# A change to a kernel

A Trainium2 kernel in raw Bass. Each change is traced through the code before it is run; then its result is given, and at the end why.

## The inputs

From the reference program:

~~~python
D_MODEL = 1024
BATCH = 1
SEQ = 128
DEPTH = 2
DEC_BATCH = 1
DEC_SEQ = 1024
PAST_LEN = 128
GRID_W = 64
N_MIXERS = 2
N_HYENA = (DEPTH + 1) // 2
N_SSD = DEPTH // 2
RMS_EPS = 1e-6
HY_SHORT_W = 3
HY_EMB = 33
HY_BANDS = (HY_EMB - 1) // 2
HY_HIDDEN = 64
HY_SHORT_DECAY_FRAC = 0.3
HY_LONG_DECAY_FRAC = 1.5
HY_DECAY_TARGET = 1e-2
HY_MAX_DECAY = math.log(HY_DECAY_TARGET) / HY_SHORT_DECAY_FRAC
HY_MIN_DECAY = math.log(HY_DECAY_TARGET) / HY_LONG_DECAY_FRAC
SSD_D_INNER = 2 * D_MODEL
SSD_HEAD_DIM = 64
SSD_HEADS = SSD_D_INNER // SSD_HEAD_DIM
SSD_GROUPS = 4
SSD_STATE = 128
SSD_CONV_W = 5
SSD_CHUNK = 128
SSD_XBC = SSD_D_INNER + 2 * SSD_GROUPS * SSD_STATE
SSD_IN = SSD_D_INNER + SSD_XBC + 2 * SSD_HEADS
N_EXPERTS = 16
EXPERT_FF = 1024
EC_FACTOR = 2
kernel_name = 'hybrid_hyena_ssd_expert_choice_dit_step'
~~~

The reference program's inputs, by name, type and shape:

~~~text
x_prompt: float32 [1, 128, 1024]
x_sample: float32 [1, 1024, 1024]
state_ssd: float32 [1, 1, 2, 32, 64, 128]
c: float32 [1, 1024]
c_ctx: float32 [1024]
norm_g: float32 [2, 2, 1024]
ada_w: float32 [2, 1024, 6144]
ada_b: float32 [2, 6144]
hy_in_w: float32 [1, 1024, 3072]
hy_in_b: float32 [1, 3072]
hy_short_w: float32 [1, 3, 3072]
hy_short_b: float32 [1, 3072]
hy_f_w1: float32 [1, 33, 64]
hy_f_b1: float32 [1, 64]
hy_f_w2: float32 [1, 64, 64]
hy_f_b2: float32 [1, 64]
hy_f_w3: float32 [1, 64, 2048]
hy_f_freq: float32 [1, 64]
hy_f_bias: float32 [1, 1024]
hy_out_w: float32 [1, 1024, 1024]
ssd_in_w: float32 [1, 1024, 5184]
ssd_conv_w: float32 [1, 5, 3072]
ssd_conv_b: float32 [1, 3072]
ssd_dt_bias: float32 [1, 2, 32]
ssd_A_log: float32 [1, 2, 32]
ssd_D: float32 [1, 32]
ssd_norm_g: float32 [1, 2048]
ssd_out_w: float32 [1, 2048, 1024]
moe_router: float32 [2, 1024, 16]
moe_w_gate: float32 [2, 16, 1024, 1024]
moe_w_up: float32 [2, 16, 1024, 1024]
moe_w_down: float32 [2, 16, 1024, 1024]
final_norm_g: float32 [1024]
~~~

## The kernel

This version passes the check below. Parts that the changes do not touch are left out, as marked.

~~~python
from contextlib import ExitStack
import numpy as np
import concourse.bass as bass
from concourse import mybir
F32 = mybir.dt.float32
F32R = mybir.dt.float32r
U32 = mybir.dt.uint32
ALU = mybir.AluOpType
ACT = mybir.ActivationFunctionType
AX = mybir.AxisListType
P = 128
D = 1024
KD = D // P
TILES = 9
CTX_ROWS = 128
LAT = 1024
TOK = CTX_ROWS + LAT
CTX, LATENT = 0, 1
EPS = 1e-6
HALF = 512
HY_HID = 64
HY_EMB = 33
NFFT = 2 * LAT
HEADS = 32
# ... lines 25 to 33 left out
GAPPED = TOK + 2
# ... lines 35 to 46 left out
class Chain:
    def __init__(self, eng, sem, base=0):
        self.eng, self.sem, self.base, self.n = eng, sem, base, 0
# ... lines 50 to 53 left out
    def link(self, ins):
        self.eng.wait_ge(self.sem, self.step(ins))
class Mem:
    def __init__(self, nc, ctx, prefix=""):
        self.nc, self.ctx, self.prefix, self.sems = nc, ctx, prefix, []
        ctx.callback(self.clear)
# ... lines 60 to 62 left out
    def sb(self, name, shape, dt=F32):
        return self.ctx.enter_context(self.nc.sbuf_tensor(self.prefix + name, shape, dt))
    def psum(self, name="banks"):
        return self.ctx.enter_context(self.nc.psum_tensor(self.prefix + name, [P, 8, HALF], F32))
    def sem(self, name):
        sem = self.nc.alloc_semaphore(name=self.prefix + name)
        self.sems.append(sem)
        return sem
ADA_SLOTS = 4
ADA_K = KD // ADA_SLOTS
FRONT_PIECES = 4
F_ROW = 16
COND_PAD = 32
class Modulation:
    def __init__(self, io, keep, ring, rows, s_in, s_acc):
        self.keep, self.ring, self.rows, self.s_in, self.s_acc = keep, ring, rows, s_in, s_acc
        self.ada = io["ada_w"].rearrange("l (u k p) n -> p l u k n", p=P, u=ADA_SLOTS)
    def load(self, sp, n):
        layer, at = n // 12, n % 12 * HALF
# ... lines 82 to 85 left out
    def product(self, pe, n, out):
        for u in range(ADA_SLOTS):
            pe.wait_ge(self.s_in[u], 16 * (n + 1))
            for k in range(ADA_K):
                for j in range(4):
                    ins = pe.matmul(out[32 * j:32 * j + 32, :], self.keep["cond_t"][:, u * ADA_K + k, :],
                                    self.ring[:, u, k, j * P:(j + 1) * P],
                                    start=(u == 0 and k == 0), stop=(u == ADA_SLOTS - 1 and k == ADA_K - 1))
            ins.then_inc(self.s_acc, 1)
# ... lines 95 to 98 left out
def phase_front(nc, io, keep):
    mod = keep["modulation"]
    rows = mod.rows
    with ExitStack() as ctx:
        m = Mem(nc, ctx, "front_")
        RING = 3
# ... lines 105 to 116 stand in the diff
        s_stage = m.sem("stage_in")
        s_rows0 = m.sem("rows_zero")
        s_bias = m.sem("bias_in")
        s_pad = m.sem("cond_padding_zero")
        s_ct = m.sem("cond_transposed")
        s_silu = m.sem("cond_ready")
        s_row = m.sem("piece_in_rows")
# ... lines 124 to 126 left out
        s_done = m.sem("params_kept")
# ... lines 128 to 134 left out
        s_xn = m.sem("scaled")
        s_xt = m.sem("x_transposed")
        s_ea = m.sem("evicted_act")
        s_ed = m.sem("evicted_dve")
# ... lines 139 to 145 stand in the diff
        def args(t, k):
            c = CTX if t == 0 else LATENT
            return keep["gain1"][:, 0, c, k:k + 1], keep["shift1"][:, 0, c, k:k + 1]
        with nc.Block() as block:
            @block.sync
            def _(sp):
                sp.dma_start(cond_rows[0:8, :], io["c_ctx"].rearrange("(k p) -> k p", p=P)).then_inc(s_c, 16)
                sp.dma_start(cond_rows[8:16, :], io["c"][0].rearrange("(k p) -> k p", p=P)).then_inc(s_c, 16)
                filt.load(sp)
                mod.load(sp, 0)
                for n in range(1, FRONT_PIECES):
                    mod.load(sp, n)
                for t in range(TILES):
# ... lines 159 to 161 left out
                    sp.dma_start(xr[:, b, :], src(t)).then_inc(s_x[b], 16)
# ... lines 163 to 170 left out
            def _(pool):
                for n, name in enumerate(("hy_f_b1", "hy_f_b2", "hy_f_freq")):
                    for half in range(2):
                        pool.dma_start(stage[F_ROW + n:F_ROW + n + 1, 3, half * HY_HID:(half + 1) * HY_HID], io[name]
# ... lines 175 to 179 left out
            def _(act):
# ... lines 181 to 190 left out
                    act.wait_ge(s_sq, t + 1)
                    act.activation(st[:, b, 1:2], st[:, b, 0:1], ACT.Sqrt, bias=keep["eps"][:, 0:1], scale=1.0 / D
                                   ).then_inc(s_rt, 1)
                def tile_evict(t):
# ... lines 195 to 210 stand in the diff
                    act.activation(cond_t[:, :, c], pb[:, 0, 8 * c:8 * c + 8], ACT.Silu).then_inc(s_silu, 1)
                act.wait_ge(s_rows0, 1)
                for layer in range(2):
                    for c in range(2):
# ... lines 215 to 221 stand in the diff
                        tile_stats(t + 1)
                    if 1 <= t <= TILES:
# ... lines 224 to 250 stand in the diff
                        pe.wait_ge(s_ea, 4 * (t - 1))
                        pe.wait_ge(s_ed, 4 * (t - 1))
                    for k in range(KD):
                        ins = pe.transpose(pb[:, 2 * (t % 2) + k // 4, (k % 4) * P:(k % 4 + 1) * P],
# ... lines 255 to 257 left out
            def _(dve):
# ... lines 259 to 261 left out
                ch.link(dve.memset(keep["eps"][:, :], EPS))
                dve.memset(st[:, :, :], 0.0).then_inc(s_pad, 1)
                def piece(n):
                    mod.finished(dve, n)
                    dve.tensor_tensor(rows[:, n, :], pb[:, PIECE_BANK[n], 0:P], rows[:, n, :], ALU.add).then_inc(s_row, 1)
                def tile_position(t):
                    b = t % RING
                    if 0 < t < TILES:
                        dve.wait_ge(s_x[b], 16 * (t // RING + 1))
                        dve.wait_ge(s_pos[t % 2], 16 * ((t + 1) // 2))
                        dve.tensor_tensor(xr[:, b, :], xr[:, b, :], pos[:, t % 2, :], ALU.add).then_inc(s_add, 1)
                def tile_scale(t):
# ... lines 274 to 276 left out
                    dve.wait_ge(s_rc, t + 1)
                    if t >= 2:
                        dve.wait_ge(s_xt, t - 1)
# ... lines 280 to 318 stand in the diff
                    if t >= 3:
# ... lines 320 to 325 stand in the diff
    if scale is not None:
        gains = keep["prm"][:, 3, layer * KD + ks.start:layer * KD + ks.stop]
        dve.scalar_tensor_tensor(keep["gain1"][:, layer, c, ks].rearrange("p (n j) -> p n j", j=4), scale, 1.0,
                                 gains.rearrange("p (n j) -> p n j", j=4), ALU.add, ALU.mult).then_inc(s_gain, 1)
def phase_norm(nc, io, keep, layer):
    x_rows = io["x_dram"].rearrange("(t p) d -> t p d", p=P)
    with ExitStack() as ctx:
# ... lines 333 to 337 left out
        hf = m.sb("h", [P, 2, KD, P])
        st = m.sb("stats", [P, 2, 3])
        pb = m.psum()
# ... lines 341 to 348 left out
        s_hi = m.sem("leading_ready")
        s_lo = m.sem("trailing_ready")
        h_hi, h_lo = keep["h_parts"]
# ... lines 352 to 354 left out
        with nc.Block() as block:
# ... lines 356 to 364 left out
            def _(act):
# ... lines 366 to 376 left out
                def tile_evict(t):
                    act.wait_ge(s_tr, t + 1)
                    if t >= 2:
                        act.wait_ge(s_lo, t - 1)
# ... lines 381 to 384 left out
                def tile_lead(t):
                    act.wait_ge(s_ea, 4 * t + 4)
                    act.wait_ge(s_ed, 4 * t + 4)
                    act.activation(h_hi[:, :, t * P:(t + 1) * P], hf[:, t % 2, :, :], ACT.Copy).then_inc(s_hi, 1)
# ... lines 389 to 408 left out
            def _(dve):
# ... lines 410 to 417 left out
                def tile_evict(t):
                    dve.wait_ge(s_tr, t + 1)
                    if t >= 2:
                        dve.wait_ge(s_lo, t - 1)
# ... lines 422 to 425 left out
                def tile_rest(t):
                    dve.wait_ge(s_hi, t + 1)
                    dve.tensor_tensor(h_lo[:, :, t * P:(t + 1) * P], hf[:, t % 2, :, :],
                                      h_hi[:, :, t * P:(t + 1) * P].bitcast(F32), ALU.subtract).then_inc(s_lo, 1)
# ... lines 430 to 438 left out
def hyena_weights(sp, io, keep, q):
    win = io["hy_in_w"][0].rearrange("(k p) (s j c) -> p k s j c", p=P, s=3, c=P)
    sp.dma_start(keep["hy_w"][:, q % 3, :, :], win[:, :, HY_PARTS[q % 3], q // 3, :]).then_inc(keep["s_hy_w"][q % 3], 16)
def phase_hyena_in(nc, io, keep):
    mod = keep["modulation"]
    rows = mod.rows
# ... lines 445 to 451 stand in the diff
        out = work[:, 0:3 * GAPPED].rearrange("p (n c) -> p n c", n=3)
# ... lines 453 to 460 stand in the diff
        s_mid = m.sem("mid_tap")
        s_cv = m.sem("convolved")
        s_dve = m.sem("dve")
# ... lines 464 to 468 left out
        s_row = m.sem("piece_in_rows")
# ... lines 470 to 473 left out
        prm = keep["prm"]
        x0_dram, u_dram = io["x0_dram"], io["u_dram"]
        LAST_BLOCK = HY_TILES // 3 - 1
        LAST = 2 * 12 - FRONT_PIECES
        FIRST_1 = 12 - FRONT_PIECES
# ... lines 479 to 491 left out
        with nc.Block() as block:
            @block.sync
            def _(sp):
# ... lines 495 to 497 left out
                def vectors(layer):
                    at = 12 * layer
                    sp.wait_ge(s_row, 12 * (layer + 1) - FRONT_PIECES)
# ... lines 501 to 505 left out
                for q in range(HY_TILES):
                    if q + 3 < HY_TILES:
                        sp.wait_ge(s_lo, q + 1)
                        hyena_weights(sp, io, keep, q + 3)
                    if q + 1 < LAST:
                        mod.load(sp, q + 1 + FRONT_PIECES)
# ... lines 512 to 515 left out
                mod.finished(sp, 23)
# ... lines 517 to 519 left out
                store_x0(sp, LAST_BLOCK, keep["s_last_stored"])
                sp.wait_ge(s_ur, HY_TILES)
                store_u(sp, LAST_BLOCK, keep["s_last_stored"])
            @block.tensor
# ... lines 524 to 529 stand in the diff
                    product3(pe, lambda piece: pb[:, bank(q) + piece, 0:THIRD],
                             (split[:, q % 2, 0, :, :], split[:, q % 2, 1, :, :]), lambda w_, k: w_[:, k, :],
                             keep["h_parts"], third).then_inc(s_mm, 1)
                def turn_piece(q):
# ... lines 534 to 558 left out
            def _(act):
                def evict(q):
                    blk, n = q // 3, q % 3
                    if q < LAST:
                        act.wait_ge(s_row, q + 1)
                    else:
                        act.wait_ge(s_mm, q + 1)
# ... lines 566 to 572 left out
                    act.activation(pad[:, pd, THIRD + 3:GAPPED + 1].rearrange("p (a c) -> p a c", c=THIRD),
                                   pb[:, bank(q) + 1:bank(q) + 3, 0:THIRD], ACT.Identity, bias=bias).then_inc(s_ev, 1)
                    act.wait_ge(s_ev, q + 1)
                    act.activation(mid[:, pd, :], pad[:, pd, 1:1 + GAPPED], ACT.Identity,
                                   bias=prm[:, 2, 96 + part * 8 + blk:97 + part * 8 + blk],
                                   scale=prm[:, 2, 24 + part * 8 + blk:25 + part * 8 + blk]).then_inc(s_mid, 1)
                def lead(q):
                    act.wait_ge(keep["s_hy_w"][q % 3], 16 * (q // 3 + 1))
                    if q >= 2:
                        act.wait_ge(s_lo, q - 1)
                        act.wait_ge(s_mm, q - 1)
                    act.activation(split[:, q % 2, 0, :, :], w[:, q % 3, :, :], ACT.Copy).then_inc(s_hi, 1)
                def evict_u(blk, gos):
                    b = blk % 2
                    for go in gos:
                        tiles = ((0, 4), (4, 8), (8, 9))[go]
                        act.wait_ge(s_tr, 3 * blk + go + 1)
                        if go == 0 and blk >= 2:
                            act.wait_ge(s_us[b], 16 * (blk // 2))
# ... lines 592 to 604 stand in the diff
                        evict_u(q // 3 - 1, (2,))
                evict_u(HY_TILES // 3 - 1, (2,))
            @block.vector
            def _(dve):
                def rest(q):
                    dve.wait_ge(s_hi, q + 1)
                    dve.tensor_tensor(split[:, q % 2, 1, :, :], w[:, q % 3, :, :],
                                      split[:, q % 2, 0, :, :].bitcast(F32), ALU.subtract).then_inc(s_lo, 1)
                def piece(q):
                    n = q + FRONT_PIECES
                    mod.finished(dve, n)
                    turned = turned_piece(q)
                    if turned is not None:
                        ks = slice(4 * (turned % 2), 4 * (turned % 2) + 4)
                        cols = turned_out(q).rearrange("p (n j w) -> p n j w", n=1, j=4)
                        for c in range(2):
                            modulation_columns(dve, keep, 1, c, ks, cols[:, :, :, c] if turned < 2 else None,
                                               cols[:, :, :, c] if turned >= 2 else None, s_gain)
                    dve.tensor_tensor(rows[:, n, :], piece_out(q), rows[:, n, :], ALU.add).then_inc(s_row, 1)
                def a_rows(layer):
                    if layer == 0:
                        dve.wait_ge(s_gin, 64)
                    dve.wait_ge(s_row, 12 * layer + 10 - FRONT_PIECES)
# ... lines 628 to 640 stand in the diff
                    if q < LAST:
                        piece(q)
                    for layer in range(2):
                        if q == 12 * layer + 10 - FRONT_PIECES:
                            a_rows(layer)
                    dve.wait_ge(s_mid, q + 1)
                    first = prm[:, 2, part * 8 + blk:part * 8 + blk + 1]
                    last = prm[:, 2, 48 + part * 8 + blk:49 + part * 8 + blk]
                    ch.link(dve.scalar_tensor_tensor(mid[:, pd, :], pad[:, pd, 0:GAPPED], first, mid[:, pd, :],
# ... lines 650 to 652 left out
                    dve.scalar_tensor_tensor(out[:, n, :], pad[:, pd, 2:2 + GAPPED], last, mid[:, pd, :],
# ... lines 654 to 659 left out
                    if q + 2 < HY_TILES:
                        rest(q + 2)
# ... lines 662 to 671 left out
TAPS = 2 * LAT + 2 * CTX_ROWS
TAP_TILES = TAPS // P
FOLD = TAPS // 2
ROUND = 1.5 * 2.0 ** 23
TWO_PI_HI = 6.28125
TWO_PI_LO = float(2 * np.pi - 6.28125)
PI_IN = 3.1415925
# ... lines 679 to 699 stand in the diff
        eng.dma_start(self.w1[:, :], io["hy_f_w1"][0]).then_inc(s_in, 16)
        for half in range(2):
            at = slice(half * HY_HID, (half + 1) * HY_HID)
            eng.dma_start(self.w2[at, :], io["hy_f_w2"][0]).then_inc(s_in, 16)
    def products(self, pe, pb, layer):
        pe.wait_ge(self.s_in, 64)
        if layer:
            pe.wait_ge(self.s_sin, 1)
        for n in range(self.PIECES):
            for half in range(2):
                at = slice(half * HY_HID, (half + 1) * HY_HID)
                cols = n * self.WIDTH
                if layer:
# ... lines 713 to 733 stand in the diff
        ch.link(dve.scalar_tensor_tensor(arg[:, :], turns[:, :], -TWO_PI_HI, arg[:, :], ALU.mult, ALU.add))
        ch.link(dve.scalar_tensor_tensor(arg[:, :], turns[:, :], -TWO_PI_LO, arg[:, :], ALU.mult, ALU.add))
        dve.tensor_scalar(arg[:, :], arg[:, :], PI_IN, -PI_IN, ALU.min, ALU.max).then_inc(self.s_arg, 1)
SQ = float(np.sqrt(0.5))
# ... lines 738 to 750 left out
CONV_TILES = (("transforms", [P, FWD_SIZE]), ("window", [P, 2, HALF]), ("u", [P, TILES, HALF]),
# ... lines 752 to 758 left out
    at = slice(h * HALF, (h + 1) * HALF)
# ... lines 760 to 769 left out
def phase_long_conv(nc, io, keep):
    with ExitStack() as ctx:
        m = Mem(nc, ctx, "conv_")
        with ExitStack() as rounded:
            rates, win_r, ut_r, taps_r, z_r, kf_ctx_r = [
                rounded.enter_context(nc.sbuf_tensor("conv_rounded_" + name, shape, F32R)) for name, shape in CONV_TILES]
# ... lines 776 to 793 left out
        pb = m.psum()
# ... lines 795 to 817 left out
        filt = keep["filt"]
# ... lines 819 to 825 left out
        with nc.Block() as block:
# ... lines 827 to 857 left out
            def _(pe):
# ... lines 859 to 866 left out
                def transform(order, leading, trailing, ctx_parts, ready, counter, free, h):
                    for at, blk in enumerate(order):
# ... lines 869 to 871 left out
                        for part in (RE, IM):
# ... lines 873 to 876 left out
                            else:
                                group, half = 2 + (blk - 2) // 2, blk % 2
                                own, other = (0, 1) if part == RE else (1, 0)
                                for which, table in ((own, 0), (other, 1 + part)):
                                    src = 2 * (group - 1) + which
# ... lines 882 to 943 left out
            def _(act):
                act.wait_ge(s_negt, 16)
                with act.Fori(0, 2) as h:
                    act.wait_ge(s_half, h * 64 + 64)
                    for n in range(TAP_TILES):
# ... lines 949 to 952 left out
                        if n == 5:
                            act.activation(kf_ctx_r[:, :, :], taps[:, 16:18, :], ACT.Copy).then_inc(s_zh, 1)
                    def lead_filter(n):
                        act.wait_ge(s_zk, h * 8 + (n + 1))
                        act.activation(kf_r[:, n, :, :], z[:, n, :, :], ACT.Copy).then_inc(s_zh, 1)
                    def keep_filter(at):
                        act.wait_ge(s_kd, h * BLOCKS + (at + (2 if ORDER[at] in (2, 4, 6) else 1)))
                        act.activation(kf(ORDER[at]), pb[:, 2 * (at % 3):2 * (at % 3) + 2, :], ACT.Copy).then_inc(s_ke, 1)
                    def lead_input(i):
                        n = INPUT_SUMS[i]
                        act.wait_ge(s_zu, h * 8 + (i + 1))
                        act.activation(lead_in[n], ut[:, 7:9, :] if n == 3 else z[:, n, :, :], ACT.Copy).then_inc(s_zh, 1)
# ... lines 965 to 967 left out
                    keep_filter(0)
                    lead_filter(2)
                    lead_filter(3)
                    keep_filter(1)
                    keep_filter(2)
                    lead_filter(4)
                    lead_filter(5)
                    keep_filter(3)
# ... lines 976 to 984 stand in the diff
                    keep_filter(7)
                    keep_filter(8)
                    for i in range(6, 8):
                        lead_input(i)
                    for ct in range(CT_HALF):
# ... lines 990 to 993 left out
                        act.activation(v[:, 0:3 * HALF].rearrange("p (a c) -> p a c", c=HALF),
                                       pb[:, 3 * (ct % 2):3 * (ct % 2) + 3, :], ACT.Copy)
                        act.activation(v[:, 3 * HALF:4 * HALF], pb[:, 6, :], ACT.Copy).then_inc(s_ve, 1)
            @block.vector
            def _(dve):
                tt_ = dve.tensor_tensor
                with dve.Fori(0, 2) as h:
# ... lines 1001 to 1011 left out
                    def rest(out, src, lead, ready):
                        dve.wait_ge(s_zh, h * 18 + ready)
                        tt_(out, src, lead.bitcast(F32), ALU.subtract).then_inc(s_zl, 1)
# ... lines 1015 to 1038 left out
                    tt_(zz(1), a, b, ALU.subtract).then_inc(s_zk, 1)
                    rest_filter(0)
                    rest_filter(1)
                    tt_(zz(2), zz(4), zz(6), ALU.subtract).then_inc(s_zk, 1)
                    tt_(zz(3), zz(7), zz(5), ALU.subtract).then_inc(s_zk, 1)
# ... lines 1044 to 1054 left out
                    stt(zz(5), q(4), -SQ, q(2), ALU.mult, ALU.subtract).then_inc(s_zk, 1)
# ... lines 1056 to 1072 left out
                    tt_(zz(2), x(0), x(2), ALU.subtract).then_inc(s_zu, 1)
                    tt_(x(3), x(3), x(1), ALU.subtract).then_inc(s_zu, 1)
                    tt_(zz(0), a, b, ALU.add).then_inc(s_zu, 1)
                    tt_(zz(1), a, b, ALU.subtract).then_inc(s_zu, 1)
# ... lines 1077 to 1081 left out
                    stt(zz(5), b, -SQ, x(2), ALU.mult, ALU.subtract).then_inc(s_zu, 1)
# ... lines 1083 to 1111 left out
                    for ct in range(CT_HALF):
                        v = vs[ct % 2]
                        dve.wait_ge(s_ve, h * CT_HALF + (ct + 1))
                        def piece(n, k=1):
                            return v[:, n * 256:(n + k) * 256]
# ... lines 1117 to 1152 left out
class Router:
    COLS = 32
    BATCHES = ((0, 5), (5, TILES))
    def __init__(self, m, io, keep, layer, pb, turn_bank, part_bank, small_bank):
        self.io, self.keep, self.layer = io, keep, layer
        self.turned = pb[:, turn_bank:turn_bank + 2, :]
        self.part = pb[:, part_bank, 0:P]
        self.logit = pb[:, small_bank, 0:EXPERTS]
        self.aff_t = pb[0:EXPERTS, small_bank, :]
        self.h_rows = io["h_dram"].rearrange("(t p) d -> t p d", p=P)
        self.hr = m.sb("h_rows", [P, 2, D])
        self.ht = m.sb("h_turned", [P, KD, P])
        self.vec = m.sb("vec", [P, 2, 2, D])
        self.wr = m.sb("router", [P, KD, self.COLS])
        self.adder = m.sb("adder", [P, EXPERTS])
        self.parts = m.sb("parts", [P, P])
        self.st = m.sb("stats", [P, 2, 3])
        self.top = m.sb("top", [P, 3, TILES])
        self.lg = m.sb("logits", [P, TILES, EXPERTS])
        self.ex = m.sb("ex", [P, TILES, EXPERTS])
        self.junk = m.sb("junk", [P, D])
        self.s_wr = m.sem("router_in")
        self.s_pad = m.sem("router_padded")
        self.s_add = m.sem("adder_ready")
        self.s_vec = m.sem("vectors_in")
        self.s_sq = m.sem("squared")
        self.s_rt = m.sem("root")
        self.s_dve = m.sem("router_dve")
        self.s_h = m.sem("h_ready")
        self.s_hs = [m.sem(f"h_stored{b}") for b in range(2)]
        self.s_tr = m.sem("h_transposed")
        self.s_ht = m.sem("ht_ready")
        self.s_pt = m.sem("partial_logits")
        self.s_pk = m.sem("parts_kept")
        self.s_lg = m.sem("logits")
        self.s_lk = m.sem("logits_kept")
        self.s_sh = m.sem("logits_less_max")
        self.s_ex = m.sem("exp_ready")
        self.s_af = m.sem("affinities")
        self.s_at = m.sem("affinity_transposed")
        self.s_ct = m.sem("affinity_kept")
    def load(self, sp):
        io, layer = self.io, self.layer
# ... lines 1196 to 1217 left out
    def keep_turned(self, act, t):
# ... lines 1219 to 1221 left out
        act.activation(self.ht[:, :, :].rearrange("p (a k) c -> p a (k c)", a=2), self.turned, ACT.Copy).then_inc(self.s_ht, 1)
    def keep_parts(self, act, t):
# ... lines 1224 to 1226 left out
        act.activation(self.parts[:, :], self.part, ACT.Copy).then_inc(self.s_pk, 1)
# ... lines 1228 to 1289 left out
    def shift(self, dve, ch, n):
# ... lines 1291 to 1293 left out
        dve.tensor_tensor(self.lg[:, a:b, :], self.lg[:, a:b, :], self.top[:, 0, a:b].unsqueeze(2).broadcast_to([P, b - a, EXPERTS]),
                          ALU.subtract).then_inc(self.s_sh, 1)
# ... lines 1296 to 1306 left out
def phase_hyena_out(nc, io, keep):
    x_rows = io["x_dram"].rearrange("(t p) d -> t p d", p=P)
    with ExitStack() as ctx:
# ... lines 1310 to 1319 left out
        pb = m.psum()
# ... lines 1321 to 1326 left out
        s_hi = m.sem("leading_ready")
        s_lo = m.sem("trailing_ready")
        s_x = [m.sem(f"x_in{b}") for b in range(3)]
        s_mm = m.sem("projected")
# ... lines 1331 to 1341 left out
        with nc.Block() as block:
            @block.sync
            def _(sp):
                def load_g(t):
                    if t >= G_RING:
                        sp.wait_ge(s_lo, lead_count(t - G_RING))
# ... lines 1348 to 1374 left out
            def _(act):
                def lead(t):
                    act.wait_ge(s_g[t % G_RING], 16 * (t // G_RING + 1))
                    if t >= 2:
                        act.wait_ge(s_mm, t - 1)
                        act.wait_ge(s_lo, lead_count(t - 2))
                    act.activation(g_parts[:, t % 2, 0, :, :], g[:, t % G_RING, :, :], ACT.Copy).then_inc(s_hi, 1)
                for half in range(2):
                    act.wait_ge(s_w[half], 16)
                    for piece in range(W_PIECES):
                        ks, cols = weight_piece(half, piece)
                        act.activation(w_parts[:, 0, ks, cols], w[:, ks, cols], ACT.Copy).then_inc(s_hi, 1)
# ... lines 1387 to 1412 left out
            def _(pe):
                def project(t, half):
                    if half == 0:
                        pe.wait_ge(s_lo, lead_count(t))
# ... lines 1417 to 1443 left out
            def _(dve):
# ... lines 1445 to 1451 left out
                def rest(t):
                    dve.wait_ge(s_hi, lead_count(t))
                    dve.tensor_tensor(g_parts[:, t % 2, 1, :, :], g[:, t % G_RING, :, :],
                                      g_parts[:, t % 2, 0, :, :].bitcast(F32), ALU.subtract).then_inc(s_lo, 1)
# ... lines 1456 to 1496 left out
PIECES = 6
# ... lines 1498 to 1501 left out
class Choice:
    def __init__(self, m, keep, pb):
        SEG = 64 + EXPERTS
        self.keep, self.pb = keep, pb
        self.vals = m.sb("vals", [SEG, CAP_LAT])
        self.idx = m.sb("idx", [SEG, CAP_LAT], U32)
        self.idxf = m.sb("idxf", [SEG, CAP_LAT])
        self.late = m.sb("late_half", [EXPERTS, 2, CAP_LAT])
        self.early = m.sb("early_wins", [EXPERTS, CAP_LAT])
        self.ctx_top = m.sb("ctx_top", [EXPERTS, 2, CAP_CTX])
        self.four = m.sb("ctx_slots_four_times", [EXPERTS, 2, 4, 32])
        self.s_top = m.sem("slots_chosen")
        self.s_it = m.sem("slots_transposed")
    def turn(self, pe):
        pb, keep, vals, idxf, four = self.pb, self.keep, self.vals, self.idxf, self.four
# ... lines 1517 to 1523 left out
    def choose(self, dve, ch):
        SEG = 64 + EXPERTS
        cur, vals, idx, idxf = self.keep["cur"], self.vals, self.idx, self.idxf
        late, early, ctx_top, four = self.late, self.early, self.ctx_top, self.four
# ... lines 1528 to 1550 left out
        keep, pb = self.keep, self.pb
# ... lines 1552 to 1564 left out
        pb = m.psum()
# ... lines 1566 to 1602 left out
        pb = m.psum()
# ... lines 1604 to 1799 left out
def phase_experts(nc, io, keep, layer):
    with ExitStack() as ctx:
# ... lines 1802 to 1814 left out
        pb = m.psum()
# ... lines 1816 to 1826 left out
        s_wh = m.sem("down_leading")
        s_wl = m.sem("down_trailing")
# ... lines 1829 to 1834 left out
        with nc.Block() as block:
# ... lines 1836 to 1875 left out
            def _(pe):
# ... lines 1877 to 1885 left out
                with pe.Fori(0, EXPERTS) as e:
                    pe.wait_ge(s_xt, e * 3 + 3)
                    for f in range(KD):
                        half, col = f // 4, (f % 4) * P
# ... lines 1890 to 1921 left out
            def _(act):
# ... lines 1923 to 1930 left out
                def lead(e, half, part):
                    if part == 0:
                        act.wait_ge(s_ring[4 + half], e * 16 + 16)
                    ks = slice(4 * part, 4 * part + 4)
                    act.activation(wd[:, half, 0, ks, :], ring[:, 4 + half, ks, :], ACT.Copy).then_inc(s_wh, 1)
# ... lines 1936 to 1952 left out
            def _(dve):
                def rest(e, half, part):
                    dve.wait_ge(s_wh, e * 4 + (2 * half + part + 1))
                    ks = slice(4 * part, 4 * part + 4)
                    dve.tensor_tensor(wd[:, half, 1, ks, :], ring[:, 4 + half, ks, :], wd[:, half, 0, ks, :].bitcast(F32),
                                      ALU.subtract).then_inc(s_wl, 1)
# ... lines 1959 to 2027 left out
    at = z_tile_of(q) * P if x is None else INNER + x * P
# ... lines 2029 to 2043 left out
GH = HEADS // GROUPS
# ... lines 2045 to 2051 left out
def phase_ssd_in(nc, io, keep):
    with ExitStack() as ctx:
        m = Mem(nc, ctx, "ssdin_")
        w, wdt, hcol = keep["ssd_w"], keep["ssd_wdt"], keep["ssd_hcol"]
        split = m.sb("w_split", [P, 2, 2, KD, P], F32R)
# ... lines 2057 to 2067 left out
        pb = m.psum()
        s_w, s_wdt = keep["s_ssd_w"], keep["s_ssd_wdt"]
        s_hi = m.sem("w_leading")
        s_lo = m.sem("w_trailing")
        s_dts = m.sem("dt_weights_split")
        s_mm = m.sem("projected")
# ... lines 2074 to 2095 left out
        prm, rates, tri, ident = keep["prm"], keep["rates"], keep["tri"], keep["ident"]
# ... lines 2097 to 2121 left out
        def columns(c):
# ... lines 2123 to 2132 left out
        with nc.Block() as block:
# ... lines 2134 to 2313 left out
            def _(act):
                ch = Chain(act, s_act)
                def lead(q):
                    if q >= TILES_IN:
                        return
                    act.wait_ge(s_w[q % SSD_RING], 16 * (q // SSD_RING + 1))
                    if q >= 2:
                        act.wait_ge(s_lo, q - 1)
                        act.wait_ge(s_mm, q - 1)
                    act.activation(split[:, q % 2, 0, :, :], w[:, q % SSD_RING, :, :], ACT.Copy).then_inc(s_hi, 1)
# ... lines 2324 to 2451 left out
            def _(dve):
                ch = Chain(dve, s_dve)
                def rest(q):
                    if q >= TILES_IN:
                        return
                    dve.wait_ge(s_hi, q + 1)
                    dve.tensor_tensor(split[:, q % 2, 1, :, :], w[:, q % SSD_RING, :, :], split[:, q % 2, 0, :, :].bitcast(F32),
                                      ALU.subtract).then_inc(s_lo, 1)
# ... lines 2460 to 2575 left out
            def _(pool):
                for q in range(TILES_IN):
                    x, s_done = xbc_tile_of(q), s_st[q % 2]
                    if x is None:
                        pool.wait_ge(s_ev, q + 1)
                        pool.dma_start(io["z_dram"][:, :, z_tile_of(q), :].rearrange("t p c -> p t c"),
                                       out[:, q % 2, 0:TOK].rearrange("p (t c) -> p t c", c=P)).then_inc(s_done, 16)
                    else:
                        pool.wait_ge(s_si, XBC_BEFORE[q] + 1)
                        group, at = (x // 4, x % 4) if x < Z_TILES else (x % 4, 4 + (x - Z_TILES) // 4)
                        pool.dma_start(io["xbc_dram"][0, :, group, at, :], out[:, q % 2, 0:P]).then_inc(s_done, 16)
                        pool.dma_start(io["xbc_dram"][1:, :, group, at, :].rearrange("t p c -> p t c"),
                                       out[:, q % 2, LAT_AT:].rearrange("p (t c) -> p t c", c=P)).then_inc(s_done, 16)
# ... lines 2589 to 2596 left out
def phase_scan(nc, io, keep):
# ... lines 2598 to 2600 left out
    with ExitStack() as ctx:
# ... lines 2602 to 2620 left out
        pb = m.psum()
# ... lines 2622 to 2650 left out
        rates, ident, tri, prm = keep["rates"], keep["ident"], keep["tri"], keep["prm"]
# ... lines 2652 to 2659 left out
        with nc.Block() as block:
            @block.sync
            def _(sp):
                def load(n):
# ... lines 2664 to 2666 left out
                    src = bass.AP(io["row_dram"].tensor, (t * 2 * HEADS + g * GH) * P, [[0, P], [HEADS * P, 2], [1, GH * P]])
                    sp.dma_start(cum[:, r, :, :, :].rearrange("p d h l -> p d (h l)"), src).then_inc(s_cum[r], 16)
# ... lines 2669 to 2752 left out
            def _(act):
# ... lines 2754 to 2758 left out
                def decays(n):
# ... lines 2760 to 2763 left out
                    for h in range(GH):
                        col = g * GH + h
# ... lines 2766 to 2794 left out
            def _(dve):
                def exponents(n):
# ... lines 2797 to 2800 left out
                    for h in range(GH):
                        col = HEADS + g * GH + h
# ... lines 2803 to 2928 left out
def build(nc, io):
    with ExitStack() as ctx:
        m = Mem(nc, ctx)
        tri = m.sb("tri", [P, 5, P])
        keep = {
# ... lines 2934 to 2937 left out
            "prm": m.sb("prm", [P, 4, 120]),
# ... lines 2939 to 2941 left out
            "s_const": ctx.enter_context(nc.semaphore("const_in")),
# ... lines 2943 to 2957 left out
        hyena = ctx.enter_context(ExitStack())
        early = Mem(nc, hyena, "hyena_")
        with nc.sbuf_tensor("hyena_rounded_work", [P, KD * D], F32R) as rounded:
            keep["hyena_work_r"] = rounded
        keep["hyena_work"] = early.sb("work", [P, KD * D])
        keep["hyout_w"] = keep["hyena_work"][:, :].rearrange("p (k n) -> p k n", k=KD)
        keep["s_g_stored"] = early.sem("g_stored")
        keep["s_hyout_w"] = [early.sem(f"hyout_w_in{half}") for half in range(2)]
        until_conv = ctx.enter_context(ExitStack())
        early = Mem(nc, until_conv, "early_")
        keep["filt"] = early.sb("filt", [P, FOLD])
        keep["negt"] = early.sb("negt", [P, TAP_TILES])
        ring = early.sb("ring", [P, ADA_SLOTS, ADA_K, HALF])
        keep["s_last_stored"] = early.sem("last_block_stored")
        keep["s_negt"], keep["s_conv_half"] = early.sem("times_in"), early.sem("filter_half_in")
        rows8 = ring[:, :, :, :].rearrange("p a b c -> p (a b) c")
        keep["conv_early"] = (rows8[:, 0, :], rows8[:, 1, :], rows8[0:1, 3, :], rows8[:, 4:8, :])
        with ExitStack() as inner:
            early = Mem(nc, inner, "hyin_early_")
            keep["modulation"] = Modulation(io, keep, ring, early.sb("mod_rows", [P, 24, P]),
# ... lines 2978 to 2983 stand in the diff
            phase_hyena_in(nc, io, keep)
        phase_long_conv(nc, io, keep)
        until_conv.close()
# ... lines 2987 to 2989 left out
        with ExitStack() as ssd:
            keep["rates"] = ssd.enter_context(nc.sbuf_tensor("rates", [P, TILES, 5, 2 * HEADS], F32))
            with ExitStack() as inner:
                keep["h_parts"] = [inner.enter_context(nc.sbuf_tensor(f"h1_{part}", [P, KD, TOK], F32R))
                                   for part in ("leading", "trailing")]
                early = Mem(nc, inner, "ssd_")
                keep["ssd_w"] = early.sb("w", [P, SSD_RING, KD, P])
                keep["ssd_wdt"] = early.sb("wdt", [P, KD, 2 * HEADS])
                keep["ssd_hcol"] = early.sb("head_columns", [2 * HEADS, 3])
                keep["s_ssd_w"] = [early.sem(f"w_in{b}") for b in range(SSD_RING)]
                keep["s_ssd_wdt"] = early.sem("dt_weights_in")
# ... lines 3001 to 3005 left out
def shape_constants():
# ... lines 3007 to 3014 left out
    def clock(n):
        at = np.concatenate([np.arange(n), n - np.arange(n)])
        at[n] = 0
# ... lines 3018 to 3069 left out
    io = {n[3:]: nc.dram_tensor(n, a.shape, F32, kind="ExternalInput").ap() for n, a in arrays.items()}
# ... lines 3071 to 3077 left out
    arrays, io = lay_out(nc, inputs)
# ... lines 3079 to 3081 left out
~~~

## The check

Each version is built for the chip and then run in the instruction-level simulator with its race detector on. The run must end, and the outputs must be finite and agree with the reference within bounds. A version can fail by a data race, a semaphore race, a deadlock, NaN or inf, wrong values, a read of memory that it has not written, or a refusal by the build. The simulator fills memory that was never written with NaN and refuses most reads of bytes that still belong to an earlier tile.

## Change 1, to the kernel above

~~~diff
--- before.py
+++ after.py
@@ -105,12 +105,16 @@
         cond_rows = m.sb("cond_rows", [16, P])
         cond_t = keep["cond_t"]
         stage = m.sb("stage", [P, 4, P])
-        filt = Filter(m, io, keep["filt"], keep["prm"])
+        filt = keep["filter_net"]
+        filt.weights(m)
+        HF = 3
+        w, split = keep["hy_w"], keep["hy_split"]
+        s_wh, s_wl = keep["s_hy_lead"], keep["s_hy_rest"]
         d_all = m.sb("d_all", [P, 1, HEADS])
         s_d = m.sem("d_in")
         work = keep["hyena_work"][:, :].rearrange("p (n d) -> p n d", d=D)
         xr, pos, xn, junk = work[:, 0:RING, :], work[:, 3:5, :], work[:, 5:7, :], work[:, 7, :]
-        hf = m.sb("h", [P, 2, KD, P])
+        hf = m.sb("h", [P, HF, KD, P])
         st = m.sb("stats", [P, 2, 3])
         pb = m.psum()
         s_c = m.sem("cond_in")
@@ -139,7 +143,7 @@
         s_hi = m.sem("leading_ready")
         s_lo = m.sem("trailing_ready")
         h_hi, h_lo = keep["h_parts"]
-        PIECE_BANK = (3, 4, 5, 6)
+        PIECE_BANK = (3, 4, 3, 4)
         PARAM_BANK, MOD_BANK = 7, 4
         def src(t):
             return io["x_prompt"][0] if t == 0 else io["x_sample"][0, (t - 1) * P:t * P, :]
@@ -195,16 +199,18 @@
                     act.wait_ge(s_xt, t + 1)
                     if t == 0:
                         act.wait_ge(s_gain, 4)
-                    if t >= 2:
-                        act.wait_ge(s_lo, t - 1)
+                    if t >= HF:
+                        act.wait_ge(s_lo, t - HF + 1)
                     for k in range(0, 4):
                         gain, shift = args(t, k)
-                        act.activation(hf[:, t % 2, k, :], pb[:, 2 * (t % 2) + k // 4, (k % 4) * P:(k % 4 + 1) * P],
+                        act.activation(hf[:, t % HF, k, :], pb[:, 2 * (t % 2) + k // 4, (k % 4) * P:(k % 4 + 1) * P],
                                        ACT.Identity, bias=shift, scale=gain).then_inc(s_ea, 1)
                 def tile_lead(t):
+                    if t == 0:
+                        act.wait_ge(filt.s_mm, 2)
                     act.wait_ge(s_ea, 4 * t + 4)
                     act.wait_ge(s_ed, 4 * t + 4)
-                    act.activation(h_hi[:, :, t * P:(t + 1) * P], hf[:, t % 2, :, :], ACT.Copy).then_inc(s_hi, 1)
+                    act.activation(h_hi[:, :, t * P:(t + 1) * P], hf[:, t % HF, :, :], ACT.Copy).then_inc(s_hi, 1)
                 act.wait_ge(s_ct, 1)
                 act.wait_ge(s_pad, 2)
                 for c in range(2):
@@ -215,7 +221,6 @@
                         act.dma_start(rows[c::32, layer * 12:layer * 12 + 12, :], row_blocks(io["ada_b"][layer])
                                       ).then_inc(s_bias, 16)
                 filt.sine(act, 0)
-                filt.sine(act, 1)
                 tile_stats(0)
                 for t in range(TILES + 2):
                     if t + 1 < TILES:
@@ -224,27 +229,33 @@
                         tile_evict(t - 1)
                     if t >= 2:
                         tile_lead(t - 2)
+                    if t == TILES:
+                        for q in range(2):
+                            act.wait_ge(keep["s_hy_w"][q], 16)
+                            act.activation(split[:, q, 0, :, :], w[:, q, :, :], ACT.Copy).then_inc(s_wh, 1)
             @block.tensor
             def _(pe):
                 pe.wait_ge(keep["s_const"], 16)
                 pe.wait_ge(s_c, 32)
                 pe.transpose(pb[:, 0, 0:16], cond_rows[:, :], keep["ident"][0:16, 0:16]).then_inc(s_ct, 1)
+                pe.wait_ge(s_silu, 2)
+                mod.product(pe, 0, pb[:, PIECE_BANK[0], 0:P])
                 pe.wait_ge(s_stage, 16 * (len(keep["param_rows"]) + 6))
                 for n, cnt in enumerate(keep["param_counts"]):
                     pe.transpose(pb[:, PARAM_BANK, n * P:n * P + cnt], stage[0:cnt, n, :],
                                  keep["ident"][0:cnt, 0:cnt]).then_inc(s_tr, 1)
-                pe.wait_ge(s_silu, 2)
+                mod.product(pe, 1, pb[:, PIECE_BANK[1], 0:P])
                 filt.products(pe, pb, 0)
-                mod.product(pe, 0, pb[:, PIECE_BANK[0], 0:P])
-                mod.product(pe, 1, pb[:, PIECE_BANK[1], 0:P])
-                filt.products(pe, pb, 1)
-                mod.product(pe, 2, pb[:, PIECE_BANK[2], 0:P])
-                mod.product(pe, 3, pb[:, PIECE_BANK[3], 0:P])
+                for n in range(2, FRONT_PIECES):
+                    pe.wait_ge(s_row, n - 1)
+                    mod.product(pe, n, pb[:, PIECE_BANK[n], 0:P])
                 pe.wait_ge(s_row, FRONT_PIECES)
                 for n in range(FRONT_PIECES):
                     ins = pe.transpose(pb[:, MOD_BANK, n * P:(n + 1) * P], rows[:, n, :], keep["ident"][:, :])
                 ins.then_inc(s_mt, 1)
-                pe.wait_ge(filt.s_arg, 2)
+                pe.wait_ge(s_done, 4)
+                filt.products(pe, pb, 1)
+                pe.wait_ge(filt.s_arg, 1)
                 for t in range(TILES):
                     pe.wait_ge(s_xn, t + 1)
                     if t >= 2:
@@ -280,39 +291,37 @@
                     dve.tensor_scalar(xn[:, b, :], xr[:, t % RING, :], st[:, b, 2:3], None, ALU.mult).then_inc(s_xn, 1)
                 def tile_evict(t):
                     dve.wait_ge(s_xt, t + 1)
-                    if t >= 2:
-                        dve.wait_ge(s_lo, t - 1)
+                    if t >= HF:
+                        dve.wait_ge(s_lo, t - HF + 1)
                     for k in range(4, KD):
                         gain, shift = args(t, k)
-                        dve.tensor_scalar(hf[:, t % 2, k, :], pb[:, 2 * (t % 2) + k // 4, (k % 4) * P:(k % 4 + 1) * P],
+                        dve.tensor_scalar(hf[:, t % HF, k, :], pb[:, 2 * (t % 2) + k // 4, (k % 4) * P:(k % 4 + 1) * P],
                                           gain, shift, ALU.mult, ALU.add).then_inc(s_ed, 1)
                 def tile_rest(t):
                     dve.wait_ge(s_hi, t + 1)
-                    dve.tensor_tensor(h_lo[:, :, t * P:(t + 1) * P], hf[:, t % 2, :, :],
+                    dve.tensor_tensor(h_lo[:, :, t * P:(t + 1) * P], hf[:, t % HF, :, :],
                                       h_hi[:, :, t * P:(t + 1) * P].bitcast(F32), ALU.subtract).then_inc(s_lo, 1)
+                dve.wait_ge(s_bias, 64)
+                piece(0)
                 dve.wait_ge(s_tr, 4)
                 for n, cnt in enumerate(keep["param_counts"]):
                     dve.tensor_copy(keep["prm"][:, n, 0:cnt], pb[:, PARAM_BANK, n * P:n * P + cnt]).then_inc(s_done, 1)
                 dve.wait_ge(s_done, 4)
+                piece(1)
                 filt.angles(dve, pb, 0)
+                piece(2)
+                piece(3)
                 dve.wait_ge(s_d, 16)
                 for h in range(2):
                     dve.tensor_copy(keep["d_skip"][h * HEAD:(h + 1) * HEAD, :], d_all[h * HEAD:(h + 1) * HEAD, 0, h::2])
-                dve.wait_ge(s_bias, 64)
-                piece(0)
-                piece(1)
-                filt.angles(dve, pb, 1)
-                piece(2)
-                piece(3)
+                tile_position(1)
                 dve.wait_ge(s_mt, 1)
                 turned = pb[:, MOD_BANK, :].rearrange("p (n j w) -> p n j w", n=FRONT_PIECES, j=4)
                 for c in range(2):
                     modulation_columns(dve, keep, 0, c, slice(0, KD), turned[:, 0:2, :, c], turned[:, 2:4, :, c], s_gain)
                 dve.wait_ge(s_gain, 4)
                 for t in range(TILES + 3):
-                    if t == 0:
-                        tile_position(1)
-                    else:
+                    if t:
                         tile_position(t + 1)
                     if t < TILES:
                         tile_scale(t)
@@ -320,6 +329,11 @@
                         tile_rest(t - 3)
                     if 1 <= t <= TILES:
                         tile_evict(t - 1)
+                    if t == TILES:
+                        for q in range(2):
+                            dve.wait_ge(s_wh, q + 1)
+                            dve.tensor_tensor(split[:, q, 1, :, :], w[:, q, :, :], split[:, q, 0, :, :].bitcast(F32),
+                                              ALU.subtract).then_inc(s_wl, 1)
 def modulation_columns(dve, keep, layer, c, ks, shift, scale, s_gain):
     if shift is not None:
         dve.tensor_copy(keep["shift1"][:, layer, c, ks].rearrange("p (n j) -> p n j", j=4), shift).then_inc(s_gain, 1)
@@ -445,7 +459,8 @@
     with ExitStack() as ctx:
         m = Mem(nc, ctx, "hyin_")
         w = keep["hy_w"]
-        split = m.sb("w_split", [P, 2, 2, KD, P], F32R)
+        split = keep["hy_split"]
+        filt = keep["filter_net"]
         pad = m.sb("pad", [P, 2, GAPPED + 2])
         mid = m.sb("mid", [P, 2, GAPPED])
         work = keep["hyena_work"]
@@ -453,8 +468,7 @@
         u = work[:, 3 * GAPPED:5 * GAPPED].rearrange("p (n c) -> p n c", n=2)
         u_rows = work[:, 5 * GAPPED:5 * GAPPED + 2 * TOK].rearrange("p (b t c) -> p b t c", b=2, c=P)
         pb = m.psum()
-        s_hi = m.sem("w_leading")
-        s_lo = m.sem("w_trailing")
+        s_hi, s_lo = keep["s_hy_lead"], keep["s_hy_rest"]
         s_mm = m.sem("projected")
         s_zero = m.sem("pads_zero")
         s_ev = m.sem("padded")
@@ -524,6 +538,8 @@
             def _(pe):
                 def project(q):
                     pe.wait_ge(s_lo, q + 1)
+                    if q == 1:
+                        pe.wait_ge(filt.s_arg, 2)
                     if q >= 2:
                         pe.wait_ge(s_ev, q - 1)
                         pe.wait_ge(s_row, min(q - 1, LAST))
@@ -592,13 +608,13 @@
                         act.activation(u_rows[:, b, tiles[0]:tiles[1], :],
                                        pb[:, 6 + go % 2, 0:(tiles[1] - tiles[0]) * P].rearrange("p (a c) -> p a c", c=P),
                                        ACT.Copy).then_inc(s_ur, 1)
-                lead(0)
-                lead(1)
                 act.wait_ge(s_zero, 6)
                 for q in range(HY_TILES):
                     evict(q)
                     if q + 2 < HY_TILES:
                         lead(q + 2)
+                    if q == 1:
+                        filt.sine(act, 1)
                     if q % 3 == 2:
                         evict_u(q // 3, (0, 1))
                     if q and q % 3 == 0:
@@ -628,13 +644,12 @@
                     at = slice(12 * layer + 8, 12 * layer + 10)
                     dve.scalar_tensor_tensor(rows[:, at, :], rows[:, at, :], 1.0, rows[:, 2 * layer:2 * layer + 2, :],
                                              ALU.add, ALU.mult).then_inc(s_ar, 2)
-                rest(0)
-                rest(1)
                 for b in range(2):
                     for at in (0, CTX_ROWS + 1, GAPPED + 1):
                         w_ = 2 if at == CTX_ROWS + 1 else 1
                         dve.memset(pad[:, b, at:at + w_], 0.0).then_inc(s_zero, 1)
                 ch = Chain(dve, s_dve)
+                filt.angles(dve, pb, 1)
                 for q in range(HY_TILES):
                     blk, n = q // 3, q % 3
                     part, pd = HY_PARTS[n], q % 2
@@ -679,21 +694,23 @@
 class Filter:
     PIECES = 3
     WIDTH = FOLD // PIECES
-    def __init__(self, m, io, filt, prm):
-        self.io, self.filt = io, filt
+    BANK = (0, 5)
+    def __init__(self, nc, m, io, filt, prm, columns, later):
+        self.io, self.filt, self.col = io, filt, columns
         self.bias, self.freq = [prm[:, 3, F_ROW + n:F_ROW + n + 1] for n in range(2)], prm[:, 3, F_ROW + 2:F_ROW + 3]
-        self.z = m.sb("tap_clock", [HY_EMB, TAPS])
-        self.w1 = m.sb("f_w1", [HY_EMB, HY_HID])
-        self.w2 = m.sb("f_w2", [P, HY_HID])
-        self.col = m.sb("f_columns", [P, 2])
-        self.arg = m.sb("angle", [P, FOLD])
-        self.turns = m.sb("turns", [P, FOLD])
-        self.h1 = self.turns
+        with ExitStack() as until_lead:
+            self.z, arg, turns = [until_lead.enter_context(nc.sbuf_tensor("filter_" + name, shape, F32)) for name, shape in
+                                  (("clock", [HY_EMB, TAPS]), ("angle", [P, FOLD]), ("turns", [P, FOLD]))]
+        self.arg, self.turns = (arg, later[:, 0:FOLD]), (turns, later[:, FOLD:2 * FOLD])
+        self.h1 = turns
         self.s_in = m.sem("filter_in")
         self.s_mm = m.sem("filter_layer")
         self.s_dve = m.sem("filter_dve")
         self.s_arg = m.sem("angle_ready")
         self.s_sin = m.sem("sine_ready")
+    def weights(self, m):
+        self.w1 = m.sb("f_w1", [HY_EMB, HY_HID])
+        self.w2 = m.sb("f_w2", [P, HY_HID])
     def load(self, eng):
         io, s_in = self.io, self.s_in
         eng.dma_start(self.z[:, :], io["zfeat"]).then_inc(s_in, 16)
@@ -713,21 +730,21 @@
                     w, src = self.w2[at, :], self.h1[at, cols:cols + self.WIDTH]
                 else:
                     w, src = self.w1[:, :], self.z[:, half * FOLD + cols:half * FOLD + cols + self.WIDTH]
-                ins = pe.matmul(pb[at, n, 0:self.WIDTH], w, src, start=True, stop=True)
+                ins = pe.matmul(pb[at, self.BANK[layer] + n, 0:self.WIDTH], w, src, start=True, stop=True)
         ins.then_inc(self.s_mm, 1)
     def sine(self, act, layer):
         act.wait_ge(self.s_arg, layer + 1)
-        act.activation((self.h1, self.filt)[layer][:, :], self.arg[:, :], ACT.Sin).then_inc(self.s_sin, 1)
+        act.activation((self.h1, self.filt)[layer][:, :], self.arg[layer][:, :], ACT.Sin).then_inc(self.s_sin, 1)
     def angles(self, dve, pb, layer):
         ch = Chain(dve, self.s_dve, layer * 7)
-        arg, turns, col = self.arg, self.turns, self.col
+        arg, turns, col = self.arg[layer], self.turns[layer], self.col
         if layer == 0:
             for n in range(2):
                 ch.link(dve.tensor_tensor(col[:, n:n + 1], self.bias[n], self.freq, ALU.mult))
         else:
             dve.wait_ge(self.s_sin, 1)
         dve.wait_ge(self.s_mm, layer + 1)
-        ch.link(dve.tensor_scalar(arg[:, :].rearrange("p (a c) -> p a c", c=self.WIDTH), pb[:, 0:self.PIECES, 0:self.WIDTH],
+        ch.link(dve.tensor_scalar(arg[:, :].rearrange("p (a c) -> p a c", c=self.WIDTH), pb[:, self.BANK[layer]:self.BANK[layer] + self.PIECES, 0:self.WIDTH],
                                   self.freq, col[:, layer:1 + layer], ALU.mult, ALU.add))
         ch.link(dve.tensor_scalar(turns[:, :], arg[:, :], 1 / (2 * np.pi), ROUND, ALU.mult, ALU.add))
         ch.link(dve.tensor_scalar(turns[:, :], turns[:, :], ROUND, None, ALU.subtract))
@@ -976,9 +993,9 @@
                     keep_filter(4)
                     lead_filter(6)
                     lead_filter(7)
-                    keep_filter(5)
                     act.wait_ge(s_u, h * 16 + 16)
                     act.activation(win_r[:, 0, :], ut[:, 0, :], ACT.Copy).then_inc(s_zh, 1)
+                    keep_filter(5)
                     keep_filter(6)
                     for i in range(6):
                         lead_input(i)
@@ -2978,6 +2995,11 @@
                                             [early.sem(f"ada_in{u}") for u in range(ADA_SLOTS)], early.sem("ada_summed"))
             keep["hy_w"] = early.sb("hyena_w", [P, 3, KD, P])
             keep["s_hy_w"] = [early.sem(f"hyena_w_in{b}") for b in range(3)]
+            keep["hy_split"] = early.sb("w_split", [P, 2, 2, KD, P], F32R)
+            keep["s_hy_lead"], keep["s_hy_rest"] = early.sem("w_leading"), early.sem("w_trailing")
+            later = keep["hyena_work"][:, 5 * GAPPED:5 * GAPPED + 2 * FOLD]
+            columns = early.sb("filter_columns", [P, 2])
+            keep["filter_net"] = Filter(nc, early, io, keep["filt"], keep["prm"], columns, later)
             keep["h_parts"] = [inner.enter_context(nc.sbuf_tensor(f"h0_{part}", [P, KD, TOK], F32R))
                                for part in ("leading", "trailing")]
             phase_front(nc, io, keep)
~~~

### Trace

1. Inventory, in diff order.
- Front setup: `filt` comes from `keep["filter_net"]`, only its weights stay in front; `hf` goes to 3 slots; `PIECE_BANK` becomes 3,4,3,4.
- Front ACT: evict waits use `HF`; `tile_lead(0)` waits `filt.s_mm` 2; `sine(act, 1)` leaves; weight leads 0 and 1 are added at t == 9.
- Front PE: products reordered, with waits on `s_row`, `s_done` and `s_arg` 1.
- Front DVE: pieces reordered, `angles(1)` leaves, `tile_position(1)` moves up, weight rests 0 and 1 are added.
- Hyena-in: `split` and its two semaphores come from `keep`; project(1) waits `s_arg` 2; leads and rests 0, 1 leave; `angles(1)` and `sine(1)` arrive.
- Filter: clock, angle and turns are allocated and released; layer 1 uses `later`; `BANK = (0, 5)`.
- Long conv: `keep_filter(5)` moves after the `win_r` copy.
- Build: the new objects are created before `h_parts`.

2. Do the released filter tensors collide with live data? Clock is 2304*4 = 9216 bytes, angle and turns 4608 each: 18432 in all. Between their release and `h_parts` only semaphores are made, so with stack allocation they lie inside the leading part of 8*1152*4 = 36864 bytes. Its first writer is `tile_lead(0)`, behind `filt.s_mm` 2. That increment sits on the last layer-1 matmul, which follows `s_sin` 1 (sine 0 wrote `h1`), which follows `s_arg` 1 (DVE finished with arg and turns). Clock was read by layer-0 matmuls earlier on PE, whose matmuls complete in program order. DVE writes only the trailing part, after `s_hi`. All old users are therefore ordered before the overwrite.

3. Front PSUM banks. The condition transpose uses bank 0; ACT reads it and PE waits `s_silu` 2. Product 0 goes to bank 3, parameters to 7, product 1 to 4, filter layer 0 to 0..2. Product 2 reuses bank 3 behind `s_row` 1 (piece 0 has read it); product 3 reuses 4 behind `s_row` 2. The four rows are turned into bank 4 behind `s_row` 4. Layer 1 goes to 5,6,7 behind `s_done` 4, so the parameter copies from bank 7 have finished. Tile transposes touch 0..3 after `s_arg` 1, which follows the DVE read of 0..2. While DVE reads the modulation from bank 4, PE is in 5..7 or 0..3. No two engines meet in a bank.

4. Can the new front order lock? DVE runs piece(0), parameter copies, piece(1), angles(0), piece(2), piece(3). Piece(0) needs product 0 and `s_bias` 64; ACT issues the four bias DMAs before its sine wait. Angles(0) needs `s_mm` 1, issued after product 1, which needs no DVE row. Product 2 needs only piece 0, product 3 only piece 1. Layer-1 products need `s_sin` 1, and ACT needs only `s_arg` 1. `tile_position(1)` waits for loads that SP issues after the four modulation loads, none of which needs a later DVE step. There is no cycle. The frequency and bias columns are read after `s_done` 4.

5. The hf ring of three. Evict(3) refills slot 0 and waits `s_lo` 1, which is rest(0). Evict(8) refills slot 2 and waits `s_lo` 6, rest(5). DVE performs rest(5) at t = 8, before its evict(8) at t = 9; rest(5) needs lead(5), issued by ACT at t = 7. Rest(0) at t = 3 needs lead(0) at ACT t = 2. The counts match and the wait is satisfiable.

6. Early weight splitting. At t = 9 ACT does evict(8), lead(7), then weight leads 0 and 1, `s_wh` = 2. DVE then does weight rests, `s_wl` = 2. Then rest(7) and rest(8) at t = 10, 11 need leads 7 and 8, both reachable. Who fills `hy_w`? The first three loads are in lines left out; hyena-in prints loads only from q + 3, and the tensor and its semaphores already lived outside the front. Nothing printed contradicts a load in front. In hyena-in, lead(2) waits `s_lo` 1 and `s_mm` 1, rest(2) waits `s_hi` 3, project(0) waits `s_lo` 1: totals carry over because both semaphores belong to the outer Mem. The reload of slot 0 waits `s_lo` 1, already true, with both reads done.

7. Do angles(1) read valid PSUM under another name? `hyin_` banks take all eight banks, so the addresses match; the first access to 5..7 is this DVE read. PE project(0) works in the first triple. `evict_u` shows banks 6 and 7 used for turned u, which needs convolved output from DVE, after angles. `bank(q)` is left out, but the `s_ev` q-1 wait shows two triples beside 6,7, so 3..5 for q = 1, guarded by `s_arg` 2. Modulation pieces share the projection's bank, as `evict` waiting on `s_row` and project waiting on it indicate. Bank 5 is guarded.

8. Is `later` free? It is columns 5770..8074 of 8192, exactly the 2304 columns of `u_rows`. Out and u end at 5770. In front these columns were xn and junk, finished through the tile chains. ACT issues sine(1) at q = 1, its first `u_rows` write at q = 2; DVE's turns end before `s_arg` 2. The sine reads ahead of that write, and between the two ACT waits in evict(2) for `s_ev` 3, an increment on an ACT activation issued after the sine. The chain base 7 equals the 2 + 5 links of layer 0.

9. Can hyena-in lock? DVE starts angles(1) with `s_sin` 1 and `s_mm` 2 already reached; project(1) then passes, evict(1) follows, then lead(3) and sine(1). `filt` is written before the conv phase starts. Progress is assured.

10. Space. Front gains 16384 + 4096 and loses 18432, net about 2 KiB. Its hf, stage, rows and weights total about 15.5 KiB against hyena-in's pad and mid, 9248 + 9232 = 18480 bytes, beside the same outer tensors. Hyena-in had the split already and grows by one padded column tensor. The printed tensors come to about 190 KiB-thousand bytes of about 212,800, so the growth is small.

11. Conv reorder. The `s_zh` sequence keeps its order; `keep_filter` increments `s_ke` only. lead_filter(7) has waited for the eighth filter sum, so window values have been used. Could the u load depend on `keep_filter(5)`? PE's block 8 reuses the banks of block 5, so a load waiting for late filter blocks would lock. The load's waits are left out; no printed line makes such a link. This remains open but unsupported.

12. Weighing. The riskiest new access is the lead write over the filter's angle memory, closed by `act.wait_ge(filt.s_mm, 2)`; next is the cross-phase PSUM read, closed by the `s_arg` 2 wait. The conv move is the residual doubt. The forecast is a pass.

Verdict before the run: it passes the check (chance of passing: 74 in 100).

### Result

The version read memory that it had not written, or went out of bounds.

~~~text
RuntimeError: Attempt to read data for psum tensor hyin_banks (id: 2) accessed memory that's potentially conflicting with
  - front_banks (line 66, 
~~~

## Trying a fix

The message, cut after "line 66", reports a read through `hyin_banks` of bytes that belong to `front_banks`; line 66 is the return in `Mem.psum`, where the latter is made. In the front, `filt.products(pe, pb, 1)` writes banks 5 to 7 through `front_banks`. Change 1 moves `filt.angles(dve, pb, 1)` into hyena-in, where `pb = m.psum()` is a new tensor. Its read of banks 5 to 7 precedes any hyena-in write there. Step 7 takes equal addresses for valid ownership, which `filt.s_mm` cannot supply. Writer and reader need one tensor. A `psum()` in the scope that encloses both phases supplies it, and no second handle can dispute the banks. The released filter tensors are each written and read through one handle, and `later` is a view of `hyena_work`; no other printed place repeats the slip.

~~~diff
--- before.py
+++ after.py
@@ -117,5 +117,5 @@
         hf = m.sb("h", [P, HF, KD, P])
         st = m.sb("stats", [P, 2, 3])
-        pb = m.psum()
+        pb = keep["hy_banks"]
         s_c = m.sem("cond_in")
         s_stage = m.sem("stage_in")
@@ -468,5 +468,5 @@
         u = work[:, 3 * GAPPED:5 * GAPPED].rearrange("p (n c) -> p n c", n=2)
         u_rows = work[:, 5 * GAPPED:5 * GAPPED + 2 * TOK].rearrange("p (b t c) -> p b t c", b=2, c=P)
-        pb = m.psum()
+        pb = keep["hy_banks"]
         s_hi, s_lo = keep["s_hy_lead"], keep["s_hy_rest"]
         s_mm = m.sem("projected")
@@ -2997,4 +2997,5 @@
             keep["s_hy_w"] = [early.sem(f"hyena_w_in{b}") for b in range(3)]
             keep["hy_split"] = early.sb("w_split", [P, 2, 2, KD, P], F32R)
+            keep["hy_banks"] = early.psum()
             keep["s_hy_lead"], keep["s_hy_rest"] = early.sem("w_leading"), early.sem("w_trailing")
             later = keep["hyena_work"][:, 5 * GAPPED:5 * GAPPED + 2 * FOLD]
~~~

Both phases now use one eight-bank tensor, so the layer-1 angles read what the layer-1 matmuls wrote under the same name. It is released with `inner`, before the long convolution makes its own banks, so PSUM never holds two such tensors. No wait or SBUF size changes. What remains is what the stop hid: the left-out `bank(q)` against banks 5 to 7, and the moved `keep_filter(5)`. Both look sound, so a pass is likely. Chance of passing: 80 in 100.

The patched version passed the check.

The run confirms that the refused read is gone and no further failure appears in the simulator; the patched version was not run on a chip. The patch adds no wait and moves no access, so it mends the declared lifetime and leaves the hardware's work as it was. The instructions and the banks that they touch are the same as before, so the patch only quiets the check. The first try's "precedes any hyena-in write there" rests on the left-out `bank(q)` and piece banks, a guess the run does not test alone.

## Why change 1 failed

The rule that decides is the simulator's refusal of bytes that still belong to an earlier tile. Before the change, both filter layers were multiplied and read inside `phase_front`, through that phase's one `pb`, so no filter result crossed the border in PSUM.

On a chip (not run) the tensor covers all eight banks of 2 KiB, so both names are the same bytes. The PSUM page says nothing resets data within a process. DVE waits for `self.s_mm` at `layer + 1`, and project(1) waits for `s_arg` 2, so only the checker appears to object.

The trace in hindsight. Step 7 went wrong. It put the right question, whether angles(1) reads valid PSUM under another name, and even noted that "the first access to 5..7 is this DVE read". It then took "so the addresses match" as enough and did not check ownership. The stated rule of the simulator, the two `pb = m.psum()` lines and step 7's own note together point to the failure before any run. Step 12 repeated the error by closing the cross-phase read with the `s_arg` 2 wait, which orders a later writer and gives the reader no title to the bytes.

Step 10 is loose in its units: "190 KiB-thousand bytes" is no unit. Read as thousands of bytes the figure stands, since the tensors whose shapes are printed make about 191500 bytes per partition in hyena-in. The limit it used, about 212,800 bytes, is about 208 KiB. Its "about 15.5 KiB" is slightly off: 12288 for `hf`, 2048 for `stage`, 512 for `cond_rows` and 512 for the two weight tensors make 15360 bytes, which is 15 KiB.

Step 11's doubt about `keep_filter(5)` is not a fault on this check: the patched version leaves that order alone and passes.

To carry over. When a change carries a result in PSUM or SBUF across a phase border, check that it is read through the tensor object that wrote it, or through a view of that object. Equal banks and a correct semaphore wait do not satisfy a checker that tracks which tensor owns the bytes.
